# Layer-0 start-up: modulation weight tiles staged through the shared `aw` slots, and the two modulation streams begun earlier in the z-projection loop

A Trainium2 kernel in Tile, reviewed for correctness before it was run.

## The reference

~~~python
import jax, jax.numpy as jnp
from jax import lax
import numpy as np
D_MODEL = 2048
BATCH = 1
SEQ = 256
DEPTH = 4
GRID_W = 64
CTX_LEN = 256
N_MIXERS = 3
D_BRANCH = D_MODEL
NORM_EPS = 1e-6
FOURIER_GROUPS = 8
HEAD_DIM = 64
N_HEADS = D_BRANCH // HEAD_DIM
N_KV_HEADS = 4
GQA_GROUP = N_HEADS // N_KV_HEADS
WINDOW = 128
BLOCK = 128
BAND = 3 * BLOCK
ROPE_BASE = 10000.0
ATTN_SCALE = HEAD_DIM ** -0.5
NEG_INF = -1e30
ATTN_IN = (N_HEADS + 2 * N_KV_HEADS) * HEAD_DIM + D_BRANCH
CONV_WIDTH = 31
N_FOURIER_LAYERS = (DEPTH + 2) // 3
N_ATTN_LAYERS = (DEPTH + 1) // 3
N_CONV_LAYERS = DEPTH // 3
kernel_name = 'hybrid_fourier_window_conformer_dit'
def rms_norm(x, g):
    xf = x.astype(jnp.float32)
    y = xf * lax.rsqrt(jnp.mean(xf * xf, axis=-1, keepdims=True) + NORM_EPS)
    return (y * g.astype(jnp.float32)).astype(x.dtype)
def layer_norm(x, g, b):
    xf = x.astype(jnp.float32)
    mu = jnp.mean(xf, axis=-1, keepdims=True)
    var = jnp.mean(jnp.square(xf - mu), axis=-1, keepdims=True)
    y = (xf - mu) * lax.rsqrt(var + NORM_EPS) * g.astype(jnp.float32) + b.astype(jnp.float32)
    return y.astype(x.dtype)
def ada_modulation(cond, w, b):
    m = jax.nn.silu(cond) @ w + b
    return jnp.split(m, 3, axis=-1)
def axial_rope_tables(n_tokens):
    rows = n_tokens // GRID_W
    row = jnp.repeat(jnp.arange(rows), GRID_W).astype(jnp.float32)
    col = jnp.tile(jnp.arange(GRID_W), rows).astype(jnp.float32)
    quarter = HEAD_DIM // 4
    inv_freq = ROPE_BASE ** (-jnp.arange(quarter, dtype=jnp.float32) / quarter)
    ang_r = row[:, None] * inv_freq[None, :]
    ang_c = col[:, None] * inv_freq[None, :]
    ang = jnp.concatenate([ang_r, ang_r, ang_c, ang_c], axis=-1)
    return jnp.cos(ang), jnp.sin(ang)
def apply_rope(x, cos, sin):
    n = x.shape[1]
    bshape = (1, n) + (1,) * (x.ndim - 3) + (HEAD_DIM,)
    xf = x.astype(jnp.float32)
    xr = xf.reshape(x.shape[:-1] + (2, 2, HEAD_DIM // 4))
    rot = jnp.stack([-xr[..., 1, :], xr[..., 0, :]], axis=-2).reshape(x.shape)
    return (xf * cos.reshape(bshape) + rot * sin.reshape(bshape)).astype(x.dtype)
def fourier_mix(h, w_in, w_out):
    b, n, _ = h.shape
    u, z = jnp.split(h @ w_in, 2, axis=-1)
    ug = u.reshape(b, n, FOURIER_GROUPS, D_BRANCH // FOURIER_GROUPS).astype(jnp.float32)
    mixed = jnp.fft.fft2(ug, axes=(1, 3), norm='ortho').real
    y = mixed.reshape(b, n, D_BRANCH).astype(h.dtype) * jax.nn.silu(z)
    return y @ w_out
def conformer_conv_mix(h, w_in, dw_w, dw_b, ln_g, ln_b, w_out):
    a, a_gate, z = jnp.split(h @ w_in, 3, axis=-1)
    g = a * jax.nn.sigmoid(a_gate)
    pad = CONV_WIDTH // 2
    y = lax.conv_general_dilated(
        g, dw_w[:, None, :].astype(g.dtype), window_strides=(1,),
        padding=[(pad, pad)], dimension_numbers=('NWC', 'WIO', 'NWC'),
        feature_group_count=D_BRANCH) + dw_b
    y = jax.nn.silu(layer_norm(y, ln_g, ln_b))
    return (y * jax.nn.silu(z)) @ w_out
def split_qkvz(h, w_in):
    b, n, _ = h.shape
    proj = h @ w_in
    q_end = N_HEADS * HEAD_DIM
    k_end = q_end + N_KV_HEADS * HEAD_DIM
    v_end = k_end + N_KV_HEADS * HEAD_DIM
    q = proj[..., :q_end].reshape(b, n, N_KV_HEADS, GQA_GROUP, HEAD_DIM)
    k = proj[..., q_end:k_end].reshape(b, n, N_KV_HEADS, HEAD_DIM)
    v = proj[..., k_end:v_end].reshape(b, n, N_KV_HEADS, HEAD_DIM)
    z = proj[..., v_end:]
    return q, k, v, z
def sink_softmax(s, sink):
    s_sink = jnp.broadcast_to(sink[None, :, :, None, None], s.shape[:-1] + (1,))
    p = jax.nn.softmax(jnp.concatenate([s, s_sink], axis=-1), axis=-1)
    return p[..., :-1]
def window_attention_mix(h, hc, w_in, sink, w_out, cos, sin, with_ctx_out):
    b, n, _ = h.shape
    n_ctx = hc.shape[1]
    n_blocks = n // BLOCK
    q, k, v, z = split_qkvz(h, w_in)
    qc, kc, vc, zc = split_qkvz(hc, w_in)
    q = apply_rope(q, cos, sin) * ATTN_SCALE
    k = apply_rope(k, cos, sin)
    sink = sink.reshape(N_KV_HEADS, GQA_GROUP).astype(jnp.float32)
    pad = ((0, 0), (BLOCK, BLOCK), (0, 0), (0, 0))
    kp = jnp.pad(k, pad)
    vp = jnp.pad(v, pad)
    q_off = jnp.arange(BLOCK)[:, None]
    k_off = jnp.arange(BAND)[None, :] - BLOCK
    rel_ok = jnp.abs(q_off - k_off) <= WINDOW
    def block(bi):
        start = bi * BLOCK
        qb = lax.dynamic_slice_in_dim(q, start, BLOCK, axis=1)
        kb = lax.dynamic_slice_in_dim(kp, start, BAND, axis=1)
        vb = lax.dynamic_slice_in_dim(vp, start, BAND, axis=1)
        kpos = start + k_off
        valid = rel_ok & (kpos >= 0) & (kpos < n)
        s_loc = jnp.einsum('bqhgd,bkhd->bhgqk', qb, kb).astype(jnp.float32)
        s_loc = jnp.where(valid, s_loc, NEG_INF)
        s_ctx = jnp.einsum('bqhgd,bkhd->bhgqk', qb, kc).astype(jnp.float32)
        p = sink_softmax(jnp.concatenate([s_loc, s_ctx], axis=-1), sink).astype(v.dtype)
        return (jnp.einsum('bhgqk,bkhd->bqhgd', p[..., :BAND], vb)
                + jnp.einsum('bhgqk,bkhd->bqhgd', p[..., BAND:], vc))
    o = lax.map(block, jnp.arange(n_blocks))
    o = jnp.moveaxis(o, 0, 1).reshape(b, n, D_BRANCH)
    out = (o * jax.nn.silu(z)) @ w_out
    if not with_ctx_out:
        return out, None
    s_c = jnp.einsum('bqhgd,bkhd->bhgqk', qc * ATTN_SCALE, kc).astype(jnp.float32)
    p_c = sink_softmax(s_c, sink).astype(vc.dtype)
    oc = jnp.einsum('bhgqk,bkhd->bqhgd', p_c, vc).reshape(b, n_ctx, D_BRANCH)
    out_c = (oc * jax.nn.silu(zc)) @ w_out
    return out, out_c
def setup_inputs(seed: int = 0) -> dict:
    key = jax.random.key(seed)
    ks = jax.random.split(key, 20)
    f32 = jnp.float32
    def nrm(k, shape, s):
        return jax.random.normal(k, shape, f32) * s
    d, e = D_MODEL, D_BRANCH
    return {
        'x': nrm(ks[0], (BATCH, SEQ, d), 1.0),
        'c': nrm(ks[1], (BATCH, d), 1.0),
        'ctx': nrm(ks[2], (BATCH, CTX_LEN, d), 1.0),
        'c_ctx': nrm(ks[3], (d,), 1.0),
        'norm_g': 1.0 + nrm(ks[4], (DEPTH, d), 0.05),
        'ada_w': nrm(ks[5], (DEPTH, d, 3 * d), 0.5 * d ** -0.5),
        'ada_b': nrm(ks[6], (DEPTH, 3 * d), 0.02),
        'four_w_in': nrm(ks[7], (N_FOURIER_LAYERS, d, 2 * e), d ** -0.5),
        'four_w_out': nrm(ks[8], (N_FOURIER_LAYERS, e, d), e ** -0.5),
        'attn_w_in': nrm(ks[9], (N_ATTN_LAYERS, d, ATTN_IN), d ** -0.5),
        'attn_sink': nrm(ks[10], (N_ATTN_LAYERS, N_HEADS), 0.5),
        'attn_w_out': nrm(ks[11], (N_ATTN_LAYERS, e, d), e ** -0.5),
        'conv_w_in': nrm(ks[12], (N_CONV_LAYERS, d, 3 * e), d ** -0.5),
        'conv_dw_w': nrm(ks[13], (N_CONV_LAYERS, CONV_WIDTH, e), CONV_WIDTH ** -0.5),
        'conv_dw_b': nrm(ks[14], (N_CONV_LAYERS, e), 0.02),
        'conv_ln_g': 1.0 + nrm(ks[15], (N_CONV_LAYERS, e), 0.05),
        'conv_ln_b': nrm(ks[16], (N_CONV_LAYERS, e), 0.02),
        'conv_w_out': nrm(ks[17], (N_CONV_LAYERS, e, d), e ** -0.5),
        'final_g': 1.0 + nrm(ks[18], (d,), 0.05),
    }
def reference(x, c, ctx, c_ctx, norm_g, ada_w, ada_b, four_w_in, four_w_out,
              attn_w_in, attn_sink, attn_w_out, conv_w_in, conv_dw_w, conv_dw_b,
              conv_ln_g, conv_ln_b, conv_w_out, final_g):
    n_tokens = x.shape[1]
    cos, sin = axial_rope_tables(n_tokens)
    for i in range(DEPTH):
        kind, j = i % N_MIXERS, i // N_MIXERS
        with_ctx = i < DEPTH - 1
        shift, scale, gate = ada_modulation(c, ada_w[i], ada_b[i])
        h = rms_norm(x, norm_g[i]) * (1.0 + scale[:, None, :]) + shift[:, None, :]
        shift_c, scale_c, gate_c = ada_modulation(c_ctx, ada_w[i], ada_b[i])
        hc = rms_norm(ctx, norm_g[i]) * (1.0 + scale_c) + shift_c
        if kind == 0:
            o = fourier_mix(h, four_w_in[j], four_w_out[j])
            oc = fourier_mix(hc, four_w_in[j], four_w_out[j]) if with_ctx else None
        elif kind == 1:
            o, oc = window_attention_mix(h, hc, attn_w_in[j], attn_sink[j], attn_w_out[j],
                                         cos, sin, with_ctx)
        else:
            conv_args = (conv_w_in[j], conv_dw_w[j], conv_dw_b[j], conv_ln_g[j],
                         conv_ln_b[j], conv_w_out[j])
            o = conformer_conv_mix(h, *conv_args)
            oc = conformer_conv_mix(hc, *conv_args) if with_ctx else None
        x = x + gate[:, None, :] * o
        if with_ctx:
            ctx = ctx + gate_c * oc
    return rms_norm(x, final_g)
_drawn_inputs = setup_inputs
def setup_inputs(seed=0):
    import zlib
    import numpy as np
    out = dict(_drawn_inputs(seed))
    spreads = {}
    factors = {'ctx': 4.026,
     'norm_g': 3.09,
     'ada_b': 2.86,
     'attn_sink': 64.0,
     'conv_dw_b': 8.0,
     'conv_ln_g': 7.604,
     'conv_ln_b': 25.312}
    for name, (base, spread) in spreads.items():
        noise = np.random.default_rng([zlib.crc32(name.encode()), seed]).standard_normal(out[name].shape)
        drawn = base * np.exp(spread * noise) if base else spread * noise
        out[name] = __import__('jax').numpy.asarray(drawn.astype(out[name].dtype))
    for name, factor in factors.items():
        out[name] = (out[name] * factor).astype(out[name].dtype)
    return out
~~~

## The kernel before

This version passed the check below.

Parts that the change does not touch are left out, as marked.

~~~python
import math
from contextlib import ExitStack
import numpy as np
import concourse.bass as bass
import concourse.tile as tile
from concourse import mybir
from concourse.masks import make_identity
from concourse._compat import with_exitstack
F32 = mybir.dt.float32
F32R = mybir.dt.float32r
BF16 = mybir.dt.bfloat16
AF = mybir.ActivationFunctionType
ALU = mybir.AluOpType
AX = mybir.AxisListType
PSUM = bass.MemoryType.PSUM
P = 128
D = 2048
KT = D // P
EPS = 1e-6
TAPS = 31
PAD = TAPS // 2
SPLIT_PRIO = 300
A0U = 7.5
T0U = 6.5
T0O = 9
T1 = 14.25
T1O = 18.25
T2 = 21
T2Z = 21
T2O = 24
T3S = 24.5
SA = 22
SV = 26
SV1 = 28
SV2 = 22
LASTK = 1
WI = 5
OWN = 1
BS = 3
BS3 = 0
JZ = 8
A0Z = 2
PB1 = 0
PB1O = 0
PB2 = 0
CSP = 15
T0A = 1
LNW = 4
RP = 300
RP2 = 0
FH = 300
FJ = 3
FK = 0
NS1 = 2
TZ = 3
AWB = 4
RB = 4
TB = 3
CH = 300
HPK = 6
RES = 200
ZG = 23
F3 = 2, 3, 6, 8
NORM = 3, 4
@with_exitstack
def dit_kernel(ctx: ExitStack, tc: tile.TileContext, x, c, ctxt, c_ctx, norm_g, ada_w, ada_b,
               four_w_in, four_w_out, attn_w_in, attn_sink, attn_w_out, conv_w_in, conv_dw_w,
               conv_dw_b, conv_ln_g, conv_ln_b, conv_w_out, final_g, dft, rope, maskc, out):
    nc = tc.nc
    mm = nc.tensor.matmul
    cp = ctx.enter_context(tc.tile_pool(name="cp", bufs=1))
    wp = ctx.enter_context(tc.tile_pool(name="wp", bufs=1))
    ps_rs = ctx.enter_context(tc.tile_pool(name="ps_rs", bufs=1, space=PSUM))
    def rs_bank(n="rsb"):
        return ps_rs.tile([P, 512], F32, tag="rs", name=nm(n))
    def pool(st, name, space=None):
        kw = {} if space is None else {"space": space}
        return st.enter_context(tc.tile_pool(name=name, bufs=1, reuse_waits="tile", **kw))
# ... lines 79 to 82 left out
    def tmp(shape=(P, 512), dt=F32):
        return wp.tile(list(shape), dt, tag="tmp", bufs=TB, name=nm("tmp"))
    ident = cp.tile([P, P], F32, name="ident")
    make_identity(nc, ident)
    ones = cp.tile([P, P], F32, name="ones")
    nc.vector.memset(ones[:], 1.0)
    eps_t = cp.tile([P, 1], F32, name="eps_t")
    nc.vector.memset(eps_t[:], EPS)
    sel = cp.tile([P, 2], F32, name="sel")
    for o in range(2):
        nc.vector.tensor_reduce(sel[:, o:o + 1], ident[:, o:o + 97:32], axis=AX.X, op=ALU.add)
    sel8 = cp.tile([P, 8], F32, name="sel8")
    nc.vector.tensor_copy(sel8[:].rearrange("p (g o) -> p g o", g=4),
                          ident[:].rearrange("p (g r) -> p g r", g=4)[:, :, 0:2])
    csil = cp.tile([P, KT, 2], F32, name="csil")
    adabT = cp.tile([P, 192], F32, name="adabT")
    ngT = cp.tile([P, 64], F32, name="ngT")
    colT = cp.tile([P, 64], F32, name="colT")
    modc = [cp.tile([P, 48, 2 if l < 2 else 1], F32, name=f"modc{l}") for l in range(4)]
    def rows_T(dst, srcs, q=nc.scalar):
        n = sum(s.shape[0] for s in srcs)
        t = tmp((P, P))
        o = 0
        for s in srcs:
            q.dma_start(t[o:o + s.shape[0], :], s)
            o += s.shape[0]
        pt = rs_bank("rt")
        nc.tensor.transpose(pt[:, :n], t[:n, :], ident[:n, :n])
        if dst is not None:
            nc.vector.tensor_copy(dst, pt[:, :n])
        return pt
    def w_rows(w, k0, c0, n=2):
        return w[k0 * P:(k0 + n) * P, c0:c0 + 512].rearrange("(k p) c -> p k c", p=P)
    def w_pairs(w, g, c0):
        return w[g * 256:(g + 1) * 256, c0:c0 + 512].rearrange("(p e) c -> p e c", e=2)
    wbox = [None, None, 0, None, 0]
    every = [0, 0]
    def w_piece(src, deint=False, lo_eng=None, n=2, prio=SPLIT_PRIO):
        pl, nb = wbox[0], 2
        if wbox[3] is not None:
            wbox[4] += 1
            if wbox[4] % 3 == 1:
                pl, nb = wbox[3], 1
        raw = pl.tile([P, 2, 512], F32, tag="raw", bufs=nb, name=nm("raw"))
        if isinstance(src, list):
            for b, v in enumerate(src):
                nc.sync.dma_start(raw[:, :, b * 256:(b + 1) * 256], v)
        else:
            nc.sync.dma_start(raw[:, 0:n, :], src)
        pl, nb = wbox[0], 2
        if wbox[1] is not None:
            wbox[2] += 1
            if wbox[2] % 3 == 1:
                pl, nb = wbox[1], 1
        hi = pl.tile([P, 2, 512], F32R, tag="whi", bufs=nb, name=nm("whi"))
        lo = pl.tile([P, 2, 512], F32R, tag="wlo", bufs=nb, name=nm("wlo"))
# ... lines 139 to 144 left out
        eng = lo_eng or nc.vector
        if every[0] and lo_eng is None:
            every[1] += 1
            if every[1] % every[0] == 0:
                eng = nc.gpsimd
        with tc.high_priority(offset=prio):
            parts = n if eng is nc.vector else 1
            h = iv.shape[1] // parts
            for a in range(parts):
                c = slice(a * h, (a + 1) * h)
# ... lines 155 to 157 left out
    def gemm_T(outs, piece, rhs, kts, pump=None, span=(0, KT), n=2, narrow=None):
        for i, kt in enumerate(kts):
            whi, wlo = piece(kt)
            for ci, (o, first) in enumerate(outs):
                for k in range(n):
                    hh, hl = rhs(kt + k)
                    a, b = whi[:, k, ci * P:(ci + 1) * P], wlo[:, k, ci * P:(ci + 1) * P]
                    st = first and kt + k == span[0]
                    mm(o, a, hh, start=st, stop=False, skip_group_check=True)
                    mm(o[:, :narrow] if narrow else o, a, hl, start=False, stop=False, skip_group_check=True)
                    mm(o, b, hh, start=False, stop=kt + k == span[1] - 1, skip_group_check=True)
            if pump:
                pump()
    def outs4(banks):
        return [(b[:], True) for b in banks]
    def outs2(banks):
        return [(b[:, 256 * h:256 * h + 256], h == 0) for b in banks for h in range(2)]
    def gemm_N(accs, piece, lhs, kts, pump=None):
        for i, kt in enumerate(kts):
            whi, wlo = piece(kt)
            for m, acc in enumerate(accs):
                for k in range(2):
                    hh, hl = lhs(kt + k, m)
                    st = kt + k == 0
                    mm(acc[:], hh, whi[:, k, :], start=st, stop=False)
                    mm(acc[:], hh, wlo[:, k, :], start=False, stop=False)
                    mm(acc[:], hl, whi[:, k, :], start=False, stop=kt + k == KT - 1)
            if pump:
                pump()
    def ada_tiles(k, n, j, pl, pa):
        w = 2 * P * n
        for q in range(4):
            if j == 0 and q > 1:
                aw = wp.tile([P, D // 2], F32, tag="aw", bufs=AWB, name=nm("aw"))[:].rearrange("p (k c) -> p k c", k=4)
            else:
                aw = pl.tile([P, 4, 512], F32, tag="aw", bufs=2, name=nm("aw"))
            for i in range(2):
                c0 = (1 - i) * D + P * k
                nc.sync.dma_start(aw[:, :, i * P * n:(i + 1) * P * n],
                                  ada_w[0, q * 512:(q + 1) * 512, c0:c0 + P * n].rearrange("(k p) c -> p k c", p=P))
            for g in range(4):
                cs = csil[:, 4 * q + g, :] if q else csil0[:, g, :]
                mm(pa[32 * g:32 * g + cs.shape[-1], :w], cs, aw[:, g, :w],
                   start=q == 0, stop=q == 3, skip_group_check=True)
            if q < 3:
                yield
        with tc.high_priority(offset=FH if j < FJ else 0):
            a = tmp()
            nc.scalar.copy(a[:, :w], pa[:, :w])
            for i in range(2 * n):
                mm(pa[:, 2 * i:2 * i + 2], a[:, i * P:(i + 1) * P], sel[:], start=True, stop=True)
            for i, c0 in enumerate((16 + k, k)):
                dst = modc[0][:, c0:c0 + n, :]
                nc.vector.tensor_add(dst, pa[:, 2 * n * i:2 * n * (i + 1)].rearrange("p (k o) -> p k o", o=2),
                                     adabT[:, c0:c0 + n].unsqueeze(2).to_broadcast([P, n, 2]))
                if i == 0:
                    nc.vector.scalar_tensor_tensor(dst, dst, 1.0, ngT[:, k:k + n].unsqueeze(2).to_broadcast([P, n, 2]),
                                                   op0=ALU.add, op1=ALU.mult)
        yield
    def ada_group(l, s, st):
        pa = acc = None
        for kt in range(KT):
            aw = st.get(l, s, kt)
            if st.pe:
                fp = pa is None
                if fp:
                    pa = psa_box[0].tile([P, 512], F32, tag="ada", name=nm("pa"))
                cs = csil[:, kt, :]
                if fp:
                    cs = wp.tile([P, 40], F32, tag="cpad", name="cpad")[:, :32]
                    nc.vector.memset(cs, 0.0)
                    nc.vector.tensor_copy(cs[:, 0:2], csil[:, kt, :])
                for g in range(4):
                    mm(pa[32 * g:32 * g + cs.shape[-1], :], cs, aw[g // 2][:, 512 * (g % 2):512 * (g % 2) + 512],
                       start=fp, stop=kt == KT - 1, skip_group_check=True)
            else:
                cc = csil[:, kt, 0:1]
                fd = acc is None
                if fd:
                    acc = cp.tile([P, D], F32, tag="adacc", name=nm("adacc"))
                w = D // 2
                for i in range(2):
                    cs = slice(w * i, w * i + w)
                    if fd:
                        ins = nc.vector.tensor_scalar(acc[:, cs], aw[i][:], cc, None, op0=ALU.mult)
                    else:
                        ins = nc.vector.scalar_tensor_tensor(acc[:, cs], aw[i][:], cc, acc[:, cs],
                                                             op0=ALU.mult, op1=ALU.add)
                    if ada_v.behind is not None:
                        tc.add_manual_dep(ins.ins, ada_v.behind.ins.name,
                                          mybir.DependencyInfo(mybir.DependencyClass.NoSync, mybir.DependencyReason.DATA),
                                          reason="the start of a layer goes first")
                        ada_v.behind = None
            yield
        no = 2 if acc is None else 1
        if acc is not None:
            fp = pa is None
            if fp:
                pa = rs_bank("pa")
            for g in range(4):
                mm(pa[32 * g:32 * g + 32, :], ones[:, :32], acc[:, 512 * g:512 * g + 512],
                   start=fp, stop=True, skip_group_check=True)
        a = tmp()
        nc.scalar.copy(a[:], pa[:])
        for j in range(4):
            mm(pa[:, 8 * j:8 * j + 8], a[:, j * P:(j + 1) * P], sel8[:], start=True, stop=True, skip_group_check=True)
        no = min(no, 2 if l < 2 else 1)
        dst = modc[l][:, 16 * s:16 * s + 16, 0:no]
        c0 = 48 * l + 16 * s
        for o in range(no):
            dv = modc[l][:, 16 * s:16 * s + 16, o].rearrange("p (g j) -> p g j", g=4)
            nc.vector.tensor_add(dv, pa[:, :32].rearrange("p (j g o) -> p g j o", g=4, o=2)[:, :, :, o],
                                 adabT[:, c0:c0 + 16].rearrange("p (g j) -> p g j", g=4))
        if s == 1:
            g = ngT[:, 16 * l:16 * l + 16].unsqueeze(2).to_broadcast([P, 16, no])
# ... lines 273 to 275 left out
    class Stream:
# ... lines 277 to 280 left out
        def get(self, l, s, kt):
            aw = []
            for h in range(2):
                t = wp.tile([P, D // 2], F32, tag="aw", bufs=AWB, name=nm("aw"))
                c0 = s * D + h * (D // 2)
                nc.sync.dma_start(t[:], ada_w[l, kt * P:(kt + 1) * P, c0:c0 + D // 2])
                aw.append(t)
            return aw
        def run(self):
            for l, s in self.todo:
                yield from ada_group(l, s, self)
        def pump(self, k):
            self.credit += k
            while self.credit >= 1 and self.done < KT * len(self.todo):
                self.credit -= 1
                self.close()
# ... lines 297 to 299 left out
        def close(self):
            if self.open:
                next(self.it)
                self.open = False
        def plan(self, quarters, steps):
            self.rate = max(0.0, (4 * quarters - self.done) / steps)
            self.goal = 4 * quarters
        def step(self):
# ... lines 308 to 311 left out
        def until(self, l, s):
            need = KT * (self.todo.index((l, s)) + 1)
            self.credit = 0.0
            self.pump(max(0, need - self.done))
            if self.done == need:
                self.close()
    ada_a = Stream(True, [(0, 2), (1, 0), (1, 1)])
    ada_v = Stream(False, [(1, 2)] + [(l, s) for l in (2, 3) for s in range(3)])
    def shift(l, kt, o):
        return modc[l][:, kt, o:o + 1]
# ... lines 322 to 325 left out
    def rstd_bc(sc, tag="ss", first=None, keep=False):
        r = wp.tile([P, 4], F32, tag="rcol", bufs=2, name=nm("rcol"))
# ... lines 328 to 338 left out
        rs = cp.tile([P, 256], F32, tag=tag, name=nm("rstd"))
        nc.scalar.copy(rs[:], pt[:, :256])
        return rs
    class Stats:
        def __init__(self, tag="ss", eng=None, late=False):
            self.k, self.tag, self.eng, self.late = 0, tag, eng or nc.vector, late
            self.ss = cp.tile([P, 256], F32, tag=tag, name=nm("ss"))
            self.last = []
        def add(self, src, out=None):
            if self.k == 0 or self.k >= KT - LASTK:
# ... lines 349 to 351 left out
            if self.k >= KT - LASTK:
                self.last.append(dst)
            elif self.k:
                self.eng.tensor_add(self.ss[:], self.ss[:], dst[:, :256])
# ... lines 356 to 363 left out
        def flush(self):
            self.pt = rs_bank("pss")
            for i, t in enumerate([self.ss] + self.last):
                self.col(t, i == 0, i == len(self.last))
        def col(self, t, first=None, stop=None):
            first = self.k == KT - LASTK if first is None else first
            stop = self.k == KT if stop is None else stop
            for m in range(2):
                mm(self.pt[:, m:m + 1], t[:, m * P:(m + 1) * P], ones[:, 0:1],
                   start=first and m == 0, stop=stop, skip_group_check=True)
        def cols(self):
            return self.pt
        def rstd(self, first=None, keep=False):
            return rstd_bc(self.cols()[:, 0:2], self.tag, first, keep)
    def sqrt_table(s):
        t = wp.tile([P, 4], F32, tag="rcol", bufs=2, name=nm("warm"))
        nc.scalar.activation(t[:, 0:1], s, AF.Sqrt)
    built = [None]
    def build_h(xt, rs, l, kt, o, hh, hl):
        t = tmp()
        n = xt.shape[-1]
        nc.vector.scalar_tensor_tensor(t[:, :n], xt, scale(l, kt, o), rs, op0=ALU.mult, op1=ALU.mult)
        nc.scalar.activation(hh, t[:, :n], AF.Identity, bias=shift(l, kt, o), scale=1.0)
# ... lines 387 to 389 left out
    WX = 258
    def new_hx(kt, w=256):
        t = hxp.tile([P, 528 if w == WX else 512], F32R, tag=f"hx{kt}", name=nm("hx"))
        hx[kt] = t[:, 0:w], t[:, 272:528] if w == WX else t[:, 256:512]
        return hx[kt][0][:, 0:256], hx[kt][1]
    class Deferred:
        def __init__(self, l):
            self.l, self.rs, self.done = l, None, 0
            t = wp.tile([P, 40], F32, tag="cpad", name=nm("sh"))
# ... lines 399 to 410 left out
        def norm(self, st):
            with tc.high_priority(offset=CH):
                st.flush()
                r = wp.tile([P, 4], F32, tag="rcol", bufs=2, name=nm("rcol"))
# ... lines 415 to 420 left out
            with tc.high_priority(offset=CH):
                self.prs = rs_bank("prs")
                mm(self.prs[:, :256], ones[:], dg[:, :256], start=True, stop=True)
                self.rs = cp.tile([P, 256], F32, tag="ss", name=nm("rstd"))
# ... lines 425 to 437 left out
    def boundary(st, l, hold=False):
# ... lines 439 to 443 left out
        with tc.high_priority(offset=CH):
            rs = st.rstd(first)
            for kt in range(2, HPK):
                build(kt, rs[:])
        ada_v.behind = built[0]
        if hold:
            yield
# ... lines 451 to 455 left out
    xT = [cp.tile([P, 256], F32, name=f"xT{k}") for k in range(KT)]
    def load_dft(pl):
        raw = tmp()
        raw2 = tmp()
        hi = pl.tile([P, 896], F32R, name=nm("dfth"))
        lo = pl.tile([P, 896], F32R, name=nm("dftl"))
# ... lines 462 to 465 left out
    def fourier_u(accs, tabs, wk, psd, ys, w, dtag):
# ... lines 467 to 469 left out
        u2 = [wk.tile([P, 512], F32, tag=f"u{m}", name=nm("u")) for m in range(len(accs) - 2)]
        for t, b in zip(u2, accs[2:]):
            nc.scalar.copy(t[:], b[:])
        for s in range(w // 256):
            if s:
                us = split_r(u2)
            bs = [psd.tile([P, 512], F32, tag=dtag, bufs=2, name=nm("pb")) for _ in range(2)]
            for g in range(2):
                yield
                for p in range(2):
                    cs = slice(g * 256 + p * P, g * 256 + p * P + P)
                    o = bs[p][:, 256 * g:256 * g + 256]
                    for m, (uh, ul) in enumerate(us):
                        mm(o, uh[:, cs], tm[0][m], start=m == 0, stop=False)
                        mm(o, uh[:, cs], tm[1][m], start=False, stop=False)
                        mm(o, ul[:, cs], tm[0][m], start=False, stop=m == 1)
            t2 = tmp()
            nc.scalar.copy(t2[:], bs[1][:])
# ... lines 488 to 494 left out
            for e, (bh, bl) in enumerate(bsp):
                if e:
                    yield
                pm = psd.tile([P, 512], F32, tag=dtag, bufs=2, name=nm("pm"))
                for q, ks in enumerate((slice(0, 258), slice(258, 512))):
                    tq = slice(e * 256 + q * P, e * 256 + q * P + P)
                    mm(pm[:, ks], th[:, tq], bh[:, ks], start=True, stop=False)
# ... lines 502 to 513 left out
    def split_r(ts, own=True):
        out = []
        for i, t in enumerate(ts):
            h, o = [rbox[0].tile([P, 512], F32R, tag="r", bufs=RB, name=nm("r")) if own or not i
# ... lines 518 to 539 left out
    hxp = ctx.enter_context(tc.tile_pool(name="hxp", bufs=1, reuse_waits="tile"))
# ... lines 541 to 544 left out
    cT = [pc_.tile([P, 2, 256], F32, tag=f"cT{k}", name=f"cT{k}") for k in range(8)]
# ... lines 546 to 551 left out
    csil0 = aw0.tile([P, 4, 32], F32, name="csil0")
# ... lines 553 to 556 left out
    pcs = rows_T(None, [c.rearrange("o (k p) -> (o k) p", p=P),
                        c_ctx.rearrange("(k p) -> k p", p=P)], nc.sync)
    nc.scalar.activation(csil[:], pcs[:, :32].rearrange("p (o k) -> p k o", o=2), AF.Silu)
    nc.vector.tensor_copy(csil0[:, :, 0:2], csil[:, 0:4, :])
    steps = [(k, 1) for k in range(NS1)] + [(k, 2) for k in range(NS1, KT, 2)]
    def ada_start(j):
        return ada_tiles(*steps[j], j, aw0, psa_box[0].tile([P, 512], F32, tag="ada", name=nm("pa")))
    nat = [[], []]
    ssn = aw0.tile([P, 16], F32, name="ssn")
    ssc = aw0.tile([P, 4], F32, name="ssc")
    def load_nat(s, src, w, tags):
        for q in range(D // w):
            for m in range(2):
                t = hp.tile([P, w], F32, tag=tags[2 * q + m], name=nm("nat"))
                nc.sync.dma_start(t[:], src[0, m * P:(m + 1) * P, q * w:(q + 1) * w])
                nat[s].append(t)
    def to_channels(s, w):
        for i, t in enumerate(nat[s]):
            q, m = i // 2, i % 2
            for h in range(w // 512):
                o = 4 * (2 * s + m) + q * (w // 512) + h
                nc.scalar.activation(sq[o % 8][:], t[:, h * 512:(h + 1) * 512], AF.Square,
                                     accum_out=ssn[:, o:o + 1])
            if s == 0 and i == 1:
                sqrt_table(ssn[:, 0:1])
            if m:
                for kk in range(w // 256):
                    pt = psA.tile([P, 512], F32, tag="acc", bufs=4, name=nm("pxt"))
# ... lines 585 to 600 left out
    sq = [hxp.tile([P, 512], F32, tag=f"hx{8 + i}", name=nm("sq")) for i in range(8)]
# ... lines 602 to 613 left out
    h0 = [(hxp.tile([P, 512], F32R, tag=f"hx{k}", name=nm("hh")),
           hp.tile([P, 512], F32R, tag=f"hl{k}", name=nm("hl"))) for k in range(KT)]
    ys = [hp.tile([P, 2, 512], F32, tag=f"y{g}", name=f"y0_{g}") for g in range(8)]
# ... lines 617 to 621 left out
        for kt in range(steps[j][0], sum(steps[j])):
            for o in os:
                build_h(cTk(kt) if o else xT[kt][:], rs[o][:], 0, kt, o,
                        *(t[:, 256 * o:256 * o + 256] for t in h0[kt]))
    nxt = ada_start(1)
    for o in range(2):
        if o:
            rs[1] = to_channels(1, 512)
        cs = slice(256 * o, 256 * o + 256)
        with tc.high_priority(offset=CH):
            h_start(0, (o,))
        for cg in range(4):
            if cg % 2:
                next(nxt)
            banks = [psA.tile([P, 512], F32, tag="acc", bufs=4, name=nm("accz")) for _ in range(2)]
            for ci, (oo, first) in enumerate(outs2(banks)):
                hh, hl = (t[:, cs] for t in h0[0])
                a, b = (t[:, cg % 2, ci * P:(ci + 1) * P] for t in w0[cg // 2])
                mm(oo, a, hh, start=first, stop=False, skip_group_check=True)
                mm(oo, a, hl, start=False, stop=False, skip_group_check=True)
                mm(oo, b, hh, start=False, stop=True, skip_group_check=True)
            for i, b in enumerate(banks):
                nc.scalar.copy(ys[2 * cg + i][:, :, cs], b[:].rearrange("p (k n) -> p k n", k=2))
    rows_T(colT[:], [conv_dw_b.rearrange("o (k p) -> (o k) p", p=P),
                     conv_ln_g.rearrange("o (k p) -> (o k) p", p=P),
                     conv_ln_b.rearrange("o (k p) -> (o k) p", p=P),
                     final_g.rearrange("(k p) -> k p", p=P)])
    h_start(1)
    last = len(steps) - 1
    ada_v.plan(TZ, max(1, 4 * (last + 1 - JZ) - 4))
    ada_a.plan(A0Z, 4)
    for j, (k0, n) in enumerate(steps):
        if j == 0:
            continue
        nxt = ada_start(j + 1) if j < last else None
        for cg in range(4):
            if nxt:
                next(nxt)
                if cg == 3:
                    h_start(j + 1)
            accs = [psA.tile([P, 512], F32, tag="acc", bufs=4, name=nm("accz")) for _ in range(4)]
            gemm_T(outs4(accs), lambda kt: w_piece(w_rows(wi, kt, D + cg * 512, n), deint=True, n=n), rhs0, (k0,),
                   span=(k0, k0 + n), n=n)
            if j >= JZ:
                ada_v.step()
            if j == last:
                ada_a.step()
            for ci in range(4):
                y = ys[2 * cg + ci // 2][:, ci % 2, :]
                nc.vector.tensor_add(y, accs[ci][:], y)
                if j == last:
                    nc.scalar.activation(y, y, AF.Silu)
    def pump0():
        between.step(2 if between.n < BS else 1)
        ada_a.step()
        ada_v.step()
    ada_a.plan(A0U, 32)
    ada_v.plan(T0U, 32)
    stp.close()
    wk = pool(l0, "wk0")
    tabs = load_dft(wk)
    rbox[0] = wk
    yh = [None] * KT
    def split_y0(kt):
        yh[kt] = (hxp.tile([P, 512], F32R, tag=f"hx{kt}", name=nm("yh")),
                  hp.tile([P, 512], F32R, tag=f"hl{kt}", name=nm("yl")))
        split(yh[kt][0][:], yh[kt][1][:], ys[kt // 2][:, kt % 2, :])
    done = [0]
    def pump3():
        pump0()
        while done[0] < min(8, 2 * cnt3[0]):
            split_y0(done[0])
            done[0] += 1
        cnt3[0] += 1
    cnt3 = [0]
    for cg in range(4):
        accs = [psA.tile([P, 512], F32, tag="acc", bufs=4, name=nm("accu")) for _ in range(4)]
# ... lines 699 to 710 left out
    while done[0] < 12:
        split_y0(done[0])
        done[0] += 1
    ada_a.until(0, 2)
    ada_a.plan(12, SA)
    ada_v.plan(T0O, SV)
    st, stc = Stats(), Stats("ssc")
    def res0(accs, cg, o):
# ... lines 719 to 724 left out
    for cg in range(4):
        accs = [psA.tile([P, 512], F32, tag="acc", bufs=4, name=nm("acco")) for _ in range(4)]
# ... lines 727 to 731 left out
        if cg == 3:
            sqrt_table(st.ss[:, 0:1])
            tail = {kt: piece(kt) for kt in range(KT - 4, KT, 2)}
            for o in range(2):
                cs = slice(256 * o, 256 * o + 256)
                gemm_T([(b[:, cs], False) for b in accs], tail.get,
                       lambda kt: (yh[kt][0][:, cs], yh[kt][1][:, cs]), range(KT - 4, KT, 2))
                res0(accs, cg, o)
                if o == 0:
                    ada_a.until(1, 1)
                    bnd = boundary(st, 1, True)
                    next(bnd)
# ... lines 744 to 752 left out
    hc = [hp.tile([P, 2, 2, 256], F32R, tag=f"hc{k}", name=f"hc{k}") for k in range(8)]
# ... lines 754 to 759 left out
    ropet = wk.tile([P, 2, 2, 2, 64], F32, name="ropet")
# ... lines 761 to 763 left out
    maskb = wk.tile([P, 2, P], BF16, name="maskb")
    nc.vector.tensor_copy(maskb[:], mraw[:, :256].rearrange("p (m k) -> p m k", m=2))
    identb = wk.tile([P, P], BF16, name="identb")
    nc.vector.tensor_copy(identb[:], ident[:])
    sk1 = wk.tile([1, 32], F32, name="sk1")
# ... lines 769 to 785 left out
    psS = pool(at, "psS1", PSUM)
    pump1 = ada_v.step
    every[:] = PB1, 0
    ada_v.plan(T1, 56)
    def accA(n):
        return psA.tile([P, 512], F32, tag="acc", bufs=3, name=nm(n))
    def psT(n):
        return psS.tile([P, 512], F32, tag="t", name=nm(n))
    def psSS(n):
        return psS.tile([P, 512], F32, tag="s", bufs=2, name=nm(n))
    nsink = wk.tile([P, 32], F32, name="nsink")
    kTh = [wk.tile([P, 512], F32R, name=f"kTh{g}") for g in range(4)]
    kTl = [wk.tile([P, 512], F32R, name=f"kTl{g}") for g in range(4)]
    vt = [wk.tile([P, 256], F32, tag=f"v{m}", name=f"v{m}") for m in range(4)]
    def do_q(g):
# ... lines 801 to 803 left out
        for m in range(2):
# ... lines 805 to 807 left out
            t = wk.tile([P, 8, 2, 64], F32R, tag="qs", bufs=2, name=nm("qs"))
# ... lines 809 to 811 left out
        for i in range(4):
# ... lines 813 to 818 left out
            t = wk.tile([P, 512], F32R, tag="qT", bufs=4, name=nm("qT"))
# ... lines 820 to 822 left out
    def do_kv():
# ... lines 824 to 828 left out
        accs = [accA("acckv"), psSS("acckv"), psSS("acckv"), psS.tile([P, 512], F32, tag="o", name="acckv")]
        gemm_N(accs, lambda kt: w_piece(w_rows(wi, kt, D)), lhs1, range(0, KT, 2))
        for m in range(4):
# ... lines 832 to 838 left out
            kd = wk.tile([P, 2, 4, 2, 64], F32R, tag="qs", bufs=2, name=nm("kd"))
# ... lines 840 to 853 left out
    def do_attn(g, qT):
        es, nmx, rsum = [], [], []
        for m in range(2):
            nmx.append(wk.tile([P, 8], F32, tag="nmx", bufs=4, name=nm("nmx")))
            rsum.append(wk.tile([P, 8], F32, tag="rsum", bufs=4, name=nm("rsum")))
        for i in range(4):
            pTs = []
            for h in (2 * i, 2 * i + 1):
                pT = hp.tile([P, 4, 2, P], F32, tag=f"hc{npt[0] % 8}", name=nm("pT"))
                npt[0] += 1
                pTs.append(pT)
                for m in range(2):
# ... lines 866 to 871 left out
                    nx = nmx[m][:, h:h + 1]
                    nc.vector.tensor_reduce(nx, s[:], axis=AX.X, op=ALU.max, negate=True)
                    nc.vector.tensor_tensor(nx, nx, nsink[:, 8 * g + h:8 * g + h + 1], op=ALU.min)
                    pe = wk.tile([P, 512], F32, tag="pe", bufs=2, name=nm("pe"))
# ... lines 876 to 881 left out
            po = psS.tile([P, 512], F32, tag="o", name=nm("po"))
# ... lines 883 to 888 left out
            for m in range(2):
                e = wk.tile([P, 2], F32, tag="es", bufs=4, name=nm("es"))
# ... lines 891 to 894 left out
                eb = wk.tile([P, 2, 64], F32, tag="eb", bufs=2, name=nm("eb"))
# ... lines 896 to 898 left out
            rb = wk.tile([P, 256], F32, tag="rb", bufs=2, name=nm("rb"))
            nc.scalar.copy(rb[:], po[:, 256:])
            j = 4 * g + i
            if j % 2 == 0:
                on[j // 2] = pc_.tile([P, 2, 256], F32, tag=f"cT{j // 2}", name=nm("on"))
# ... lines 904 to 913 left out
    for g in range(4):
        accs = [accA("accz") for _ in range(2)]
        gemm_T(outs2(accs), lambda kt: w_piece(w_rows(wi, kt, 2560 + g * 512)), rhsx, range(0, KT, 2), pump1)
        for i in range(2):
# ... lines 918 to 921 left out
            t = hp.tile([P, 2, 512], F32R, tag=f"hc{2 * g + i}", name=nm("yh1"))
# ... lines 923 to 928 left out
    def acc2(s, n=2):
        return [psA.tile([P, 512], F32, tag="acc", bufs=4, name=nm(s)) for _ in range(n)]
    def out_proj(l, piece, rhs, pmp, after, nxt=None):
# ... lines 932 to 936 left out
        for g, q in order:
            if q == 0:
                banks[g] = acc2("acco")
            if (g, q) == (6, 0) and nxt:
                dfr = nxt()
            if (g, q) == (7, 0) and not nxt:
                sqrt_table(st.ss[:, 0:1])
            whi, wlo = piece(q, g)
            for b in range(2):
                for k in range(2):
                    kt = 4 * q + 2 * b + k
                    for ci, o in enumerate(banks[g]):
                        cs = slice(256 * b + ci * P, 256 * b + ci * P + P)
                        mm(o[:], whi[:, k, cs], rhs(kt), start=kt == 0, stop=False, skip_group_check=True)
                        mm(o[:, :256], wlo[:, k, cs], rhs(kt)[:, :256], start=False, stop=kt == KT - 1,
                           skip_group_check=True)
            pmp()
# ... lines 954 to 956 left out
            if q == 3:
                for ci, o in enumerate(banks.pop(g)):
                    kt = 2 * g + ci
                    with tc.high_priority(offset=RES):
# ... lines 961 to 979 left out
    def first_chunk(dfr, st, banks, piece, pump):
# ... lines 981 to 990 left out
        gemm_T([(b[:, 0:WX], True) for b in banks], piece, dfr.rhs, range(0, KT, 2), pm, narrow=256)
    ada_v.until(1, 2)
    ada_v.plan(T1O, SV1)
    if not PB1O:
        every[0] = 0
    st = out_proj(1, o_rows(attn_w_out[0]), lambda kt: yh[kt // 2][:, kt % 2, :], pump1, None)
    ada_v.until(2, 1)
    list(boundary(st, 2))
    every[0] = 0
# ... lines 1000 to 1007 left out
    NP = 256 + 2 * PAD
    gp = [wk.tile([P, NP], F32, tag=f"gp{i}", name=f"gp{i}") for i in range(4)]
    for t in gp:
        nc.gpsimd.memset(t[:], 0.0)
    cv = [wk.tile([P, 256], F32, tag=f"cv{k}", name=f"cv{k}") for k in range(KT)]
    csum = wk.tile([P, 256], F32, name="csum")
    dwT = wk.tile([P, KT, 32], F32, name="dwT")
    def load_dw():
        for i in range(4):
            t = tmp((TAPS, 512))
            nc.scalar.dma_start(t[:TAPS, :], conv_dw_w[0, :, i * 512:(i + 1) * 512])
            pt = psD.tile([P, 512], F32, tag="cv", bufs=2, name=nm("pdw"))
# ... lines 1020 to 1024 left out
    def lo_eng():
        cnt[0] += 1
        return nc.vector if cnt[0] <= PB2 else nc.gpsimd
    ada_v.pe = True
    ada_v.plan(T2, 64)
    pump2 = ada_v.step
    def piece_ga(kt, cg):
        return w_piece([wi[kt * P:(kt + 2) * P, c0:c0 + 256].rearrange("(k p) c -> p k c", p=P)
                        for c0 in (cg * 256, D + cg * 256)], lo_eng=lo_eng())
    for cg in range(8):
        accs = acc2("accg")
        sa = wk.tile([P, 512], F32, tag="sa", bufs=2, name=nm("sa"))
        sg = wk.tile([P, 512], F32, tag="sg", bufs=2, name=nm("sg"))
# ... lines 1038 to 1042 left out
        for ci in range(2):
# ... lines 1044 to 1046 left out
            pv = psD.tile([P, 512], F32, tag="cv", bufs=2, name=nm("pv"))
# ... lines 1048 to 1063 left out
    def ln_part():
        for _ in range(LNW):
            yield
        pmean = psD.tile([P, 512], F32, tag="cv", bufs=2, name="pmean")
        mm(pmean[:, :256], ones[:], csum[:], start=True, stop=True)
        nc.scalar.mul(pmean[:, :256], pmean[:, :256], 1.0 / D)
        psq = psD.tile([P, 512], F32, tag="cv", bufs=2, name="psq")
# ... lines 1071 to 1079 left out
        for kt in range(KT):
            while kt >= len(zall):
                yield
            nc.vector.tensor_mul(cv[kt][:], cv[kt][:], rs2)
# ... lines 1084 to 1087 left out
            if kt % 2:
                yield
    ada_v.pe = False
    ada_v.plan(T2Z, 32)
    yh = [hp.tile([P, 2, 256], F32R, tag=f"yh{k}", name=f"yh2_{k}") for k in range(KT)]
    zall = []
# ... lines 1094 to 1096 left out
    LNP = 0
    for cg in range(4):
# ... lines 1099 to 1101 left out
        for i in range(2):
            zt = wk.tile([P, 512], F32, tag="zt", bufs=8, name=nm("zt"))
# ... lines 1104 to 1107 left out
    between.finish()
    ada_v.plan(T2O, SV2)
    def nxt3():
        ada_v.until(3, 1)
        ada_v.plan(T3S, 8)
        return Deferred(3)
    st, dfr = out_proj(2, o_rows(conv_w_out[0]), lambda kt: yh[kt][:].rearrange("p a n -> p (a n)"), pump2, None, nxt3)
# ... lines 1115 to 1121 left out
    ys = [hp.tile([P, 2, 256], F32, tag=f"y{g}", name=f"y3_{g}") for g in range(8)]
    yh = [hp.tile([P, 2, 256], F32R, tag=f"yh{k}", name=f"yh3_{k}") for k in range(KT)]
    ada_v.plan(28, 60)
    rbox[0] = wk
    def pump5():
        between.n += 1
        if between.n in F3:
            next(between.it, None)
        ada_v.step()
    def pump5u():
        ada_v.step()
        dfr.build(2)
    def split_y3(cg):
# ... lines 1135 to 1137 left out
    for cg in range(4):
# ... lines 1139 to 1146 left out
        else:
            banks = acc2("accz") + [psD.tile([P, 512], F32, tag="cv", bufs=2, name=nm("accz")) for _ in range(2)]
            first_chunk(dfr, st, banks, piece_z, pump5)
            for i, b in enumerate(banks):
                dfr.leave(ys[i // 2][:, i % 2, :], b, AF.Silu, i)
        accs = acc2("accu")
        gemm_N(accs, lambda kt: w_piece(w_rows(wi, kt, cg * 512)),
               lambda kt, m: (hx[kt][0][:, m * P:(m + 1) * P], hx[kt][1][:, m * P:(m + 1) * P]),
               range(0, KT, 2), pump5u if cg == 0 else ada_v.step)
        between.put(fourier_u(accs, tabs, wk, psD, ys[2 * cg:2 * cg + 2], 256, "cv"))
    ada_v.until(3, 2)
    cnt3 = [0]
    def pump6():
# ... lines 1160 to 1163 left out
    onat = [[wk.tile([P, 512], F32, name=f"on{m}_{q}") for q in range(4)] for m in range(2)]
    xg = {}
    def fin(kt):
        t = wk.tile([P, 256], F32, tag="xg", bufs=5, name=nm("xg"))
        nc.scalar.mul(t[:], xT[kt][:], colT[:, 48 + kt:49 + kt])
        xg[kt] = t
        if kt % 4 == 3:
            for m in range(2):
                pt = psD.tile([P, 512], F32, tag="cv", bufs=2, name=nm("pfin"))
# ... lines 1173 to 1176 left out
    rf = wk.tile([P, 2], F32, name="rf")
    nc.scalar.activation(rf[:], st.cols()[:, 0:2], AF.Sqrt, bias=eps_t[:], scale=1.0 / D)
    nc.vector.reciprocal(rf[:], rf[:])
    for q in range(4):
        for m in range(2):
            nc.vector.tensor_scalar(onat[m][q][:], onat[m][q][:], rf[:, m:m + 1], None, op0=ALU.mult)
            nc.sync.dma_start(out[0, m * P:(m + 1) * P, q * 512:(q + 1) * 512], onat[m][q][:])
    l3.close()
    xs.close()
    wst.close()
def _dft():
    n = np.arange(128, dtype=np.float64)[:, None]
    s = np.arange(128, dtype=np.float64)[None, :]
    w = 2.0 * np.pi / 256.0
    cs = [(np.cos(w * n * (2 * s + e)), np.sin(w * n * (2 * s + e))) for e in range(2)]
    parts = [t for ct in cs for t in ct]
    parts += [cs[0][0][:, :65], cs[0][1][:, 1:64], cs[1][0][:, :64], cs[1][1][:, :64], -cs[1][0][:, :64], -cs[1][1][:, :64]]
    return np.ascontiguousarray((np.concatenate(parts, axis=1) / 16.0).astype(np.float32))
def _rope():
# ... lines 1196 to 1202 left out
    sgn = np.tile(np.repeat(np.array([-1.0, 1.0], np.float32), 16), 2)[None, :]
# ... lines 1204 to 1213 left out
_INS = ['x', 'c', 'ctx', 'c_ctx', 'norm_g', 'ada_w', 'ada_b', 'four_w_in', 'four_w_out', 'attn_w_in',
        'attn_sink', 'attn_w_out', 'conv_w_in', 'conv_dw_w', 'conv_dw_b', 'conv_ln_g', 'conv_ln_b',
        'conv_w_out', 'final_g']
_OUTS = [((1, 256, 2048), 'float32')]
def kernel(**inputs):
# ... lines 1219 to 1224 left out
    for name, a in data.items():
        arrays[f"in_{name}_dram"] = a
        args.append(nc.dram_tensor(f"in_{name}_dram", a.shape, mybir.dt.from_np(a.dtype), kind="ExternalInput").ap())
    for i, (shape, dtype) in enumerate(_OUTS):
        dt = mybir.dt.from_np(np.dtype(dtype))
        args.append(nc.dram_tensor(f"out_{i}_dram", shape, dt, kind="ExternalOutput").ap())
    with tile.TileContext(nc) as tc:
        dit_kernel(tc, *args)
    r = _run(nc, [arrays], core_ids=[0])
    got = tuple(r.results[0][f"out_{i}_dram"] for i in range(len(_OUTS)))
    return got[0]
~~~

## The change

The change keeps weight DMA busy during the start of layer 0. The second half of every modulation step's weights (`q > 1`) now goes through the four shared `aw` slots, split into two half-size tiles when a step covers two channel tiles. The vector stream `ada_v` starts at step `JZ = 2`. The tensor-engine stream `ada_a` starts at step `JA = 6`, and both plans are spread over the longer run of steps.

~~~diff
--- before.py
+++ after.py
@@ -37,9 +37,10 @@
 WI = 5
 OWN = 1
 BS = 3
 BS3 = 0
-JZ = 8
+JZ = 2
+JA = 6
 A0Z = 2
 PB1 = 0
 PB1O = 0
 PB2 = 0
@@ -186,19 +187,23 @@
                 pump()
     def ada_tiles(k, n, j, pl, pa):
         w = 2 * P * n
         for q in range(4):
-            if j == 0 and q > 1:
-                aw = wp.tile([P, D // 2], F32, tag="aw", bufs=AWB, name=nm("aw"))[:].rearrange("p (k c) -> p k c", k=4)
+            if q > 1:
+                aws = [wp.tile([P, D // 2], F32, tag="aw", bufs=AWB, name=nm("aw"))[:]
+                       .rearrange("p (k c) -> p k c", k=4 // n) for _ in range(n)]
             else:
-                aw = pl.tile([P, 4, 512], F32, tag="aw", bufs=2, name=nm("aw"))
-            for i in range(2):
-                c0 = (1 - i) * D + P * k
-                nc.sync.dma_start(aw[:, :, i * P * n:(i + 1) * P * n],
-                                  ada_w[0, q * 512:(q + 1) * 512, c0:c0 + P * n].rearrange("(k p) c -> p k c", p=P))
+                aws = [pl.tile([P, 4, 512], F32, tag="aw", bufs=2, name=nm("aw"))[:]]
+            r = 4 // len(aws)
+            for h, aw in enumerate(aws):
+                for i in range(2):
+                    c0 = (1 - i) * D + P * k
+                    r0 = q * 512 + h * r * P
+                    nc.sync.dma_start(aw[:, :, i * P * n:(i + 1) * P * n],
+                                      ada_w[0, r0:r0 + r * P, c0:c0 + P * n].rearrange("(k p) c -> p k c", p=P))
             for g in range(4):
                 cs = csil[:, 4 * q + g, :] if q else csil0[:, g, :]
-                mm(pa[32 * g:32 * g + cs.shape[-1], :w], cs, aw[:, g, :w],
+                mm(pa[32 * g:32 * g + cs.shape[-1], :w], cs, aws[g // r][:, g % r, :w],
                    start=q == 0, stop=q == 3, skip_group_check=True)
             if q < 3:
                 yield
         with tc.high_priority(offset=FH if j < FJ else 0):
@@ -647,10 +652,10 @@
                      conv_ln_b.rearrange("o (k p) -> (o k) p", p=P),
                      final_g.rearrange("(k p) -> k p", p=P)])
     h_start(1)
     last = len(steps) - 1
-    ada_v.plan(TZ, max(1, 4 * (last + 1 - JZ) - 4))
-    ada_a.plan(A0Z, 4)
+    ada_v.plan(TZ, 4 * (last + 1 - JZ) - 2)
+    ada_a.plan(A0Z, 4 * (last + 1 - JA) - 2)
     for j, (k0, n) in enumerate(steps):
         if j == 0:
             continue
         nxt = ada_start(j + 1) if j < last else None
@@ -663,9 +668,9 @@
             gemm_T(outs4(accs), lambda kt: w_piece(w_rows(wi, kt, D + cg * 512, n), deint=True, n=n), rhs0, (k0,),
                    span=(k0, k0 + n), n=n)
             if j >= JZ:
                 ada_v.step()
-            if j == last:
+            if j >= JA:
                 ada_a.step()
             for ci in range(4):
                 y = ys[2 * cg + ci // 2][:, ci % 2, :]
                 nc.vector.tensor_add(y, accs[ci][:], y)
~~~

## The check

The check is the build for the chip, then a run in the instruction-level simulator with its race detector on. The run must end, and the outputs must be finite and agree with the reference within bounds. The ways it can end:

A. it passes
B. a data race: two accesses to the same memory (SBUF, PSUM or DRAM) that nothing orders, a PSUM bank conflict among them
C. a semaphore race: a wait that different increments can meet, or an increment or clear that is not ordered with a wait and can change what the wait sees
D. deadlock or hang: instructions wait on each other for ever, whether the build finds the cycle, the simulator stops, or the run times out
E. NaN or inf turns up in an output or on the way
F. wrong values: finite, but they differ from the reference by more than the check allows
G. a read of memory that was never written or still holds another tile's data, or an access out of bounds
H. the build refuses the kernel: no space, an operand or instruction that the hardware rules do not allow, or a check of the builder such as low-precision accumulation
I. the chip stops the program with an error

## The review, before the run

**New tile shapes (safe).** For `n == 1` there is one `[P, 1024]` tile viewed as 4×256, so `r = 4` and `w = 256`. For `n == 2` there are two tiles viewed as 2×512, so `r = 2` and `w = 512`. The operand `aws[g // r][:, g % r, :w]` and the rows `r0 = q*512 + h*r*P` still give row block `4*q + g`, which matches `csil[:, 4*q+g, :]`. Every byte read is written by the two DMAs `i = 0, 1`.

**`ada_v` from step 2 (safe).** The plan is 12 chunks over 26 steps. Each chunk takes two `aw` slots. The vector engine drains them into `adacc`, needing only the DMA and `csil`. Twelve is below 16, so no group finish falls inside the loop. These slots always come free.

**`ada_a` from step 6 (least trusted).** Both `ada_start` and the first chunk of `ada_group` allocate from `psa_box[0]` with `tag="ada"` and no `bufs`. The `pool` helper fixes `bufs=1`. The lines creating this pool are left out, so the bank count has to support that reading.
- The Trainium skill's page "PSUM — Partial Sum Buffer" gives eight 2 KiB banks per partition, and each `[P, 512]` fp32 tile fills one.
- `rs` takes 1, `acc` with `bufs=4` takes 4, and the layer-0 `fourier_u` pair (`bufs=2`) takes 2.
- The stream's `pa` stays open from the z loop into the u phase, past `stp.close()`, so its pool coexists with all of these. One bank remains, so `ada` has one slot.

Before the change, `if j == last: ada_a.step()` ran only when `nxt` was None. Every `ada_tiles` accumulator was finished by then, and one slot was enough.

**Trip j = 6.** `len(steps)` is 9 and `last` is 8. `ada_a.plan(2, 10)` gives rate 8/10 = 0.8. `nxt = ada_start(7)`, whose accumulator is called pa7 here.
- cg 0: q=0 opens pa7. Credit becomes 0.8.
- cg 1: q=1 runs. Credit is 1.6, so stream chunk 0 takes two `aw` slots. Its matmul needs a new `ada` tile, which waits for pa7's release.
- cg 2: q=2 takes two `aw` slots, its matmuls run into pa7, and the slots are freed. Credit is 1.4, so chunk 1 takes two `aw` slots, also blocked on the bank.
- cg 3: q=3 needs two `aw` slots. Chunks 0 and 1 hold all four (`AWB = 4`).

The cycle is: q=3 waits for `aw`, `aw` waits for the stream's matmuls, those wait for the `ada` bank, and pa7 holds that bank until q=3 and its epilogue run. The scheduler may reorder other ready work, but tiles of one tag are first written in code order, so q=3 cannot overtake chunk 1.

**If the left-out `step` paced differently.** The next tile fails anyway. The stream's `pa` is first written before pa8, the accumulator of step 8, and needs 16 chunks plus a finish before release. Only 8 are planned inside the loop. pa8 waits for that release, while step 8's q=2 and q=3 take 2 + 2 = 4 `aw` slots, which chunks 8 to 15 need later in code order. `h_start(8)` and the final z step depend on pa8.

**Races and semaphores.** Tile generates the ordering, and the change adds no manual synchronisation.

**Numerics.** Product terms and the `start=q == 0` flags are unchanged, so nothing new is added there.

**What would save it.** A second `ada` slot would let pa7 and the stream's tile coexist, and the change would then be sound. The bank count leaves no room for one.

Chances: A 9%, B 1%, C 1%, D 84%, E 0.5%, F 1.5%, G 1%, H 1.5%, I 0.5%.

Forecast: D

## The result

The version deadlocked.

~~~text
DeadlockException: Deadlock detected!
Tile cpad_3171 (needed by I-3172, InstMemset from kernel.py::233) is waiting for a slot of tag 'cpad' (without tag= or offset=, a tile's tag is its name) of pool 'wp' (bufs=1); all of that tag's slots are held by cpad_1805.
Tile pa_362_1804 (needed by I-1808, InstMatmult from kernel.py::236) is waiting for a slot of tag 'ada' of pool 'psada0' (bufs=1); all of that tag's slots are held by pa_341_1703.
Tile aw_374_1874 (needed by I-1876, InstDMACopy from kernel.py::201) is waiting for a slot of tag 'aw' of pool 'wp' (bufs=4); all of that tag's slots are held by aw_360_1800, aw_361_1802, aw_372_1862, aw_373_1864.
Tile whi_420_2088 (needed by I-2090, InstTensorCopy from kernel.py::156) is waiting for a slot of tag 'whi' of pool 'wA' (bufs=2); all of that tag's slots are held by whi_399_1977, whi_409_2032.
Tile raw_446_2223 (needed by I-2224, InstDMACopy from kernel.py::132) is waiting for a slot of tag 'raw' of pool 'wA' (bufs=2); all of that tag's slots are held by raw_419_2086, raw_435_2169.
If the tiles on a line above must be live at the same time, raise bufs= for their tag or give some of them another tag.
  line 1236, in kernel: with tile.TileContext(nc) as tc:
~~~

## The repair

A later version passed the same check. Against the failing version:

~~~diff
--- before.py
+++ after.py
@@ -33,19 +33,19 @@
 SV = 26
 SV1 = 28
 SV2 = 22
 LASTK = 1
 WI = 5
 OWN = 1
 BS = 3
 BS3 = 0
 JZ = 2
-JA = 6
+JA = 8
 A0Z = 2
 PB1 = 0
 PB1O = 0
 PB2 = 0
 CSP = 15
 T0A = 1
 LNW = 4
 RP = 300
 RP2 = 0
~~~

## Why

**The lines.** `if j >= JA:` with `JA = 6` starts the tensor-engine stream while `nxt = ada_start(j + 1) if j < last else None` still opens accumulators. Both sides draw on tag `ada`, which has one slot. The new `if q > 1:` branch also makes both draw on the four `aw` slots of `wp`.

**Placing the tiles.** `nm` is left out, but the printed numbers fit one running counter. Start from `pa_341`, opened at the top of a trip:
- cg 0 takes 342 (`aw`, q=0), 343–346 (`accz`) and 347–349 (`raw`, `whi`, `wlo`).
- cg 1 takes 350 for q=1 and 351–357 for the gemm. An `ada_v` chunk takes 358–359. Stream chunk 0 takes `aw_360`, `aw_361` and `pa_362`.
- cg 2 takes 363–364 for q=2 and 365–371 for the gemm. Chunk 1 takes `aw_372` and `aw_373`.
- cg 3 begins with q=3 asking for `aw_374`.

The next trip also opens an accumulator (392). Counting on gives its `whi_399` at cg 0, `whi_409` at cg 1, and `raw_419` and `whi_420` at cg 2, all as printed. Trip 8 opens none, so that next trip is at most 7. The stream never steps before trip 6. The holding trip is therefore j = 6, and `pa_341` belongs to step 7.

**The cycle.** In code order the tiles are `pa_341`, chunk 0 (`aw_360`, `aw_361`, `pa_362`), q=2, chunk 1 (`aw_372`, `aw_373`), then q=3 (`aw_374`).
1. `aw_374` waits for an `aw` slot. Chunks 0 and 1 hold all four.
2. Those slots are freed only by the chunks' matmuls, which write `pa_362`.
3. `pa_362` waits for the `ada` slot held by `pa_341`.
4. `pa_341` is released only after step 7's q=3 matmuls and epilogue, which need `aw_374` and its partner.

**The other lines are knock-on.** `cpad_1805` is read by chunk 0's blocked matmuls, so a later group's `cpad_3171` waits. `whi_399` and `whi_409` feed trip 7's z matmuls. Those need `h_start(7)`, hence step 7's modulation, hence `pa_341`. `whi_420`, `raw_419` and the later `raw` tiles queue behind them.

**The repair.** `JA = 8` is its only line. With `last = 8`, within this loop the stream again steps only in the trip where `nxt` is None. Step 8's accumulator has its q=3 and epilogue at cg 3 of trip 7, before the first stream chunk in code order. No `ada_tiles` request for `aw` or for the bank can then come after an `ada_a` chunk. That cures the cycle. The new staging and `JZ = 2` stay and pass, so neither is a fault alone. The plan's step count becomes 4·1 − 2 = 2, which is pacing only.

**Not settled.** `JA = 6` with the old staging was not run. `JA = 7` was not run either. It would still open step 8's accumulator before the stream's tile, and two chunks issued before q=2 or q=3 would again fill `aw`. A second `ada` slot was not run.

## On a chip

Nothing reaches a chip: the scheduler found the cycle while the kernel was being built, so no program came out. Were the same order of slot waits enforced by hand with semaphores, the engines would wait for ever, which the Trainium skill's page "Debugging Trainium Hangs" lists as an unsatisfiable set of semaphore waits. That second point rests on the page and on the cycle in the code, not on a run.

## The review in hindsight

The review was right, and its trip trace matches the tool's tile names. The deciding step was noticing that `if j == last: ada_a.step()` had run only when `nxt` was None, so one `ada` slot had been enough. It then played trip 6 cg by cg against `AWB = 4`: "cg 3: q=3 needs two `aw` slots. Chunks 0 and 1 hold all four". The message shows exactly those holders.

`bufs=1` for the `ada` tag was read from the `pool` helper, and the tool confirms it for `psada0`.

Its closing remark was firmer than its evidence. It says that with a second `ada` slot "the change would then be sound", and that the bank count leaves no room. Neither was run, and the lines that open the PSUM pools are left out. It noticed the old gate but did not offer moving `JA` back to `last` as the remedy, which is what the repair did.

## What to carry to other kernels

When a background stream is moved earlier, list every tag it shares with the foreground work it now overlaps, and count the slots of all of them together. Here one accumulator slot and four staging slots closed a cycle that neither count shows alone. Look for a consumer that takes staging slots before its accumulator can have a slot, while the accumulator's present holder still needs staging slots later in code order. A guard such as `j == last` may be what keeps two users of one slot apart, so find out what it protects before widening it.
